# A change to a kernel

A Trainium2 kernel in raw Bass. Each change is traced through the code before it is run; then its result is given, and at the end why.

## The inputs

From the reference program:

~~~python
D_MODEL = 2048
BATCH = 1
SEQ = 256
DEPTH = 1
HEAD_DIM = 128
N_HEADS_TOTAL = D_MODEL // HEAD_DIM
N_HEADS_A = N_HEADS_TOTAL // 2
N_HEADS_B = N_HEADS_TOTAL - N_HEADS_A
DIFF_QK_DIM = HEAD_DIM // 2
WIDTH_A = N_HEADS_A * HEAD_DIM
WIDTH_B = N_HEADS_B * HEAD_DIM
MIX_WIDTH = WIDTH_A + WIDTH_B
IN_PROJ_WIDTH = 3 * WIDTH_A + 3 * WIDTH_B
DILATED_PATTERNS = ((128, 1), (512, 4), (2048, 16))
D_FF = -(-8 * D_MODEL // (3 * 256)) * 256
ROPE_THETA = 10000.0
RMS_EPS = 1e-6
Q_BLOCK = 128
CHUNK = 64
ROPE_THETA_2 = 500000.0
N_MEM = 256
EPS = 1e-6
MLA_HEADS = 8
MLA_NOPE = 128
MLA_ROPE = 64
MLA_V = 128
MLA_Q_LORA = 512
MLA_KV_LORA = 256
DSA_HEADS = 8
DSA_HEAD_DIM = 128
DSA_ROT = DSA_HEAD_DIM // 4
IDX_HEADS = 16
IDX_DIM = 64
IDX_ROT = IDX_DIM // 4
TOPK_MAX = 256
X_HEADS = 4
X_HEAD_DIM = 128
D_FF_2 = 4 * D_MODEL
MIX_WIDTH_2 = MLA_HEADS * MLA_V + DSA_HEADS * DSA_HEAD_DIM
D_IN = int(sum(IN_SPLITS))
_drawn_inputs = setup_inputs
def setup_inputs(seed=0):
    out = dict(first_inputs(seed))
    for name, value in second_inputs(seed + 1).items():
        if name != "x":
            out[name + "_2"] = value
    return out
def setup_inputs(seed=0):
    import zlib
    import numpy as np
    out = dict(_drawn_inputs(seed))
    spreads = {}
    factors = {'g_out_a': 2.715,
     'lambda_q1': 2.81,
     'lambda_k1': 8.0,
     'lambda_q2': 8.0,
     'g_subln_b': 3.432,
     'g_mix_2': 2.994,
     'g_cq_2': 8.0,
     'g_ckv_2': 8.0,
     'g_cross_2': 8.0,
     'g_mem_2': 8.0,
     'g_mlp_2': 9.739,
     'g_final_2': 7.868}
    for name, (base, spread) in spreads.items():
        noise = np.random.default_rng([zlib.crc32(name.encode()), seed]).standard_normal(out[name].shape)
        drawn = base * np.exp(spread * noise) if base else spread * noise
        out[name] = __import__('jax').numpy.asarray(drawn.astype(out[name].dtype))
    for name, factor in factors.items():
        out[name] = (out[name] * factor).astype(out[name].dtype)
    return out
~~~

## The kernel

This version passes the check below. Parts that the changes do not touch are left out, as marked.

~~~python
import numpy as np
import concourse.bass as bass
from concourse import mybir
F32 = mybir.dt.float32
F32R = mybir.dt.float32r
I32 = mybir.dt.int32
ALU = mybir.AluOpType
ACT = mybir.ActivationFunctionType
AX = mybir.AxisListType.X
P = 128
S = 256
MT = S // P
D = 2048
KD = D // P
DFF1, DFF2 = 5632, 8192
IN1, IN2 = 6144, 5008
BANK = 512
RAW, SPLIT = 8, 4
TILE = 1024
# ... lines 20 to 25 left out
KB = 1024
# ... lines 27 to 36 left out
O_CQ, O_CKV, O_KR, O_QD, O_KD, O_VD, O_QI, O_KI, O_WI = 0, 512, 768, 832, 1856, 2880, 3904, 4928, 4992
# ... lines 38 to 54 left out
    def __init__(self, sem, step=1):
        self.sem, self.step, self.n, self.values, self.counted = sem, step, 0, {}, False
    def next(self, *name):
        self.n += self.step
        self.values[name] = self.n
        return self.sem, self.step
    def at(self, *name):
        return self.sem, self.values[name] if self.counted else 1
# ... lines 63 to 69 left out
def build(nc, a, out):
# ... lines 71 to 73 left out
    for name, size in (("raw", 32 * KB), ("whi", 16 * KB), ("wlo", 16 * KB), ("x", 16 * KB), ("h", 32 * KB),
                       ("big", 64 * KB), ("acc", 16 * KB), ("rope", 8 * KB), ("mem", 8 * KB), ("small", 7 * KB + 256)):
        plan[name] = (at_, size)
        at_ += size
    def sb(name, region, off, shape, dt=F32):
        start, size = plan[region]
# ... lines 80 to 86 stand in the diff
    h_both = sb("h_both", "h", 0, [2, KD, S], F32R)
    h_hi, h_lo = h_both[:, 0, :, :], h_both[:, 1, :, :]
    acc = [sb(f"ada_acc{i}", "acc", 8 * KB * i, [D]) for i in range(2)]
    kxT = sb("cross_kT", "mem", 0, [4, S])
    vx = sb("cross_v", "mem", 4 * KB, [MT, 512])
# ... lines 92 to 128 left out
    hid2 = sb("hidden2_T", "big", 0, [DFF2 // P, S])
    sg1 = sb("silu_gate", "big", 58 * KB, [MT, BANK])
    up_lo = [sb(f"up_low_part{i}", "acc", 8 * KB * i, [4, S]) for i in range(2)]
    up_sum = [sb(f"up_sum{i}", "acc", 8 * KB * i + 4 * KB, [4, S]) for i in range(2)]
    row_root = sb("root_in_all_rows", "mem", 0, [S])
    root_diag = sb("root_diagonals", "mem", KB, [MT, P])
    ones_up = sb("ones_for_root", "mem", 2 * KB, [P])
    src_hi = [sb(f"src_hi{i}", "rope", KB * i, [S], F32R) for i in range(4)]
    src_lo = [sb(f"src_lo{i}", "rope", 4 * KB + KB * i, [S], F32R) for i in range(4)]
# ... lines 138 to 144 stand in the diff
    ang = sb("angles", "h", 3 * KB, [MT, NROT])
    rnd = sb("turns", "h", 5 * KB, [MT, NROT])
    angr = sb("reduced", "h", 7 * KB, [2, MT, NROT])
    lamv = sb("lambda_rows", "h", 10 * KB, [4, 64])
    sil_t = sb("silu_tmp", "h", 11 * KB, [KD])
    post_tmp = [sb(f"post_tmp{m}", "big", (24 + 8 * m) * KB, [D]) for m in range(MT)]
    half_junks = [sb(f"half_junk{m}", "h", (24 + 4 * m) * KB, [TILE]) for m in range(MT)]
# ... lines 152 to 174 left out
    KM = [mla_k0[:, :, :], pj[:, :, O_QD + 512:O_QD + 1024]]
    VM = [mla_v0[:, :, :], pj[:, :, O_KD + 512:O_KD + 1024]]
    QM = [pj[:, :, O_VD:O_VD + 512], pj[:, :, O_VD + 512:O_VD + 1024]]
# ... lines 178 to 188 left out
    ps = nc.alloc_psum_tensor("ps", [P, 8, BANK], F32)
    def r32(ap):
        return ap.bitcast(F32)
    weights = []
    def col_tiles(w, nk, c0, width=BANK):
        n0 = len(weights)
        for j in range(nk // 2):
            rows = w[2 * j * P:(2 * j + 2) * P, c0:c0 + width]
            weights.append((rows.rearrange("(k p) n -> p k n", p=P), width))
        return n0
    def row_tiles(w, *orders):
        n0 = len(weights)
        for half, order in enumerate(orders):
            for kt in order:
                weights.append((w[kt * P:(kt + 1) * P, half * TILE:(half + 1) * TILE], 0))
        return n0
# ... lines 205 to 224 left out
    def slot_2(kind, i, w, nk, c0, width=BANK):
# ... lines 226 to 247 left out
    slot2_at = {n0 - BEAT2: x for x, (_, _, n0, _, _) in enumerate(SLOTS2)}
    slot2_of = {n - BEAT2: x for x, (_, _, n0, nk, _) in enumerate(SLOTS2) for n in range(n0, n0 + nk // 2)}
    IN2_X = {i: x for x, (kind, i, _, _, _) in enumerate(SLOTS2) if kind == "in2"}
    QB_X = {i: x for x, (kind, i, _, _, _) in enumerate(SLOTS2) if kind == "qb"}
    QX_ORDER = [(0, 0), (0, 1), (1, 0), (0, 2), (0, 3), (1, 1), (1, 2), (1, 3)]
    N_QX = len(weights)
    for half, j in QX_ORDER:
# ... lines 255 to 262 stand in the diff
    ACC_OF = (0, None, 1, 1, 0, 1)
    ada_at = {n: [] for n in range(N_END)}
    ADA_FIRST = [0, 1, 2, 3, 4, 5]
    for i in range(6, 64):
        ada_at[(i - 6) // 2].append(i)
# ... lines 268 to 274 left out
    IN_LAST = (4, 12, 20, 28)
# ... lines 276 to 288 left out
    BANKS = {"attn": ((0, 2), (4, 6)), "ffn": ((0, 6), (2, 4)), "mix": ((0, 2), (4, 6)), "cross": ((0, 2), (4, 6)), "mlp": ((0, 4), (2, 6))}
# ... lines 290 to 296 left out
    w_fetch, ada_fetch = {}, {}
    def fetch_weight(n):
        w_fetch[n] = len(fetches)
# ... lines 300 to 302 left out
        fetches.append(("ada", i))
    for i in ADA_FIRST[:4]:
        fetch_ada(i)
    fetch_weight(0)
    for i in ADA_FIRST[4:]:
# ... lines 308 to 317 stand in the diff
        return signals[-1]
    s_raw = [signal(f"s_raw{r}", 16) for r in range(RAW)]
    s_parc, s_park, s_parl, s_par, s_parg, s_mem, s_x, s_gfin, s_out = (signal(n, 16) for n in ("s_par_c", "s_par_k", "s_par_l", "s_par", "s_par_g", "s_mem", "s_x", "s_gfin", "s_out"))
    s_hi, s_lo, s_mm, s_ada = (signal(n) for n in ("s_hi", "s_lo", "s_mm", "s_ada"))
    s_srch, s_srcl = signal("s_src_hi"), signal("s_src_lo")
    s_v, s_a, s_g = signal("s_vector_own"), signal("s_scalar_own"), signal("s_pool_own")
    s_vec2, s_half, s_one, s_ones, s_ct, s_c, s_colt, s_cols, s_sile, s_sil1, s_lam, s_lame, s_ang, s_trig = (
        signal(n) for n in ("s_vec2_zeroed", "s_minus_half", "s_one", "s_ones", "s_c_transposed", "s_c", "s_cols_transposed", "s_cols", "s_silu_exp", "s_silu",
                            "s_lambda_sums", "s_lambda_exp", "s_angles", "s_trig"))
# ... lines 327 to 334 left out
        signal(n) for n in ("s_qk_transposed", "s_qk_copied", "s_scores", "s_maxima", "s_exps", "s_weights", "s_p_transposed",
                            "s_p_copied", "s_pv", "s_out_vector", "s_out_scalar"))
# ... lines 337 to 339 left out
    s_y, s_yf, s_xa, s_half0 = signal("s_rows_done"), signal("s_rows_read"), signal("s_x_added"), signal("s_first_half_read")
    s_ge, s_gm, s_um, s_hidt, s_hide = (signal(n) for n in ("s_gate_exp", "s_gate_product", "s_up_product", "s_hidden_transposed", "s_hidden_copied"))
    s_upr, s_ups, s_uph = signal("s_up_low_part"), signal("s_up_sum"), signal("s_up_squared")
    s_rdg, s_rsp, s_rrow = signal("s_root_diagonals"), signal("s_root_spread"), signal("s_root_rows")
    s_twv, s_twt, s_twc = signal("s_keys_twice"), signal("s_keys_transposed"), signal("s_keys_copied")
    s_qit, s_qie, s_ixs, s_ixr, s_ixv = (signal(n) for n in ("s_idx_q_transposed", "s_idx_q_copied", "s_idx_scores", "s_idx_relu", "s_idx_summed"))
    s_ltv, s_ltt, s_lth, s_ltl = (signal(n) for n in ("s_latents", "s_latents_transposed", "s_latents_hi", "s_latents_lo"))
# ... lines 347 to 352 stand in the diff
    for g in range(4):
        QT, KT = (w[:, :].rearrange("p (u n) -> p u n", u=4) for w in work1[:2])
        qk = lambda base, g=g: [(mu * S + m * P, proj[:, m, base + 512 * mu + P * g:base + 512 * mu + P * (g + 1)]) for mu in range(2) for m in range(MT)]
        units.append(dict(
            name=f"B{g}", p=1, par=g % 2, diff=True, normed=True, nkts=(1, 2), scale=64 ** -0.5, buf=work1, q=qk(3072), k=qk(4096),
# ... lines 358 to 398 left out
    def mix2_parts(kt, n=1):
# ... lines 400 to 424 left out
    def sync_program(Y):
# ... lines 426 to 429 left out
        for f, (kind, i) in enumerate(fetches):
# ... lines 431 to 441 left out
            if kind == "w":
                src, width = weights[i]
                dst = raw[r][:, 0:2 * width].rearrange("p (k n) -> p k n", k=src.shape[1]) if width else raw[r][:, :]
                if i in w_also:
                    also, c0 = w_also[i]
                    Y.dma_start(dst[:, :, c0:width], also).then_inc(*s_raw[r].next(f))
                    dst = dst[:, :, 0:c0]
            elif i < 64:
                _, c, kt = ADA[i]
                src = a["w_ada"][0][kt * P:(kt + 1) * P, 0:2 * D].rearrange("p (t n) -> p t n", t=2)[:, :, c * BANK:(c + 1) * BANK]
                dst = raw[r][:, :].rearrange("p (t n) -> p t n", t=2)
            else:
                part, kt, half = ADA[i]
# ... lines 455 to 461 left out
        for b in range(2):
            for c in range(2):
                Y.wait_ge(*(s_fin.at(1, 1, b) if c else s_fina.at(1, b)))
                c0 = c * TILE + b * BANK
                Y.dma_start(out[0, P:S, c0:c0 + BANK], x[:, 1, c0:c0 + BANK]).then_inc(*s_out.next(1, c, b))
        Y.wait_ge(*s_out.now())
    def pool_program(G):
# ... lines 469 to 487 left out
        def rows(name, slot):
            for m in range(MT):
                G.wait_ge(*s_sqs.at(name, m))
                root(slot + m, 1, 1.0 / D, name, m)
        rows("x", 0)
        rows("mem", 2)
        def own(ins):
            ins.then_inc(*s_g.next())
            G.wait_ge(*s_g.now())
# ... lines 497 to 527 left out
        G.wait_ge(*s_sqs.at("final", 1, 0))
        G.wait_ge(*s_sqs.at("final", 1, 1, 0))
        own(G.tensor_tensor(sq[:, s0:s0 + 1], sq[:, s0:s0 + 1], sq[:, s0 + 2:s0 + 3], ALU.add))
        G.wait_ge(*s_sqs.at("final", 1, 1, 1))
        own(G.tensor_tensor(sq[:, s0:s0 + 1], sq[:, s0:s0 + 1], sq[:, LAST_SLOT:LAST_SLOT + 1], ALU.add))
        root(s0, 1, 1.0 / D, "final", 1)
    def tensor_program(T):
# ... lines 535 to 538 left out
        def products(dst, ah, al, bh, bl, first, last):
            T.matmul(dst, ah, bh, start=first, stop=False)
            T.matmul(dst, al, bh, start=False, stop=False)
            return T.matmul(dst, ah, bl, start=False, stop=last)
        def col_tile(n, j, nk, b0, hi, lo, between=None):
            width = weights[n][1]
            T.wait_ge(*s_lo.at(n))
            wh, wl = whi[n % SPLIT], wlo[n % SPLIT]
            for kk in range(2):
                k, c = 2 * j + kk, slice(kk * width, (kk + 1) * width)
                for m in range(MT):
                    c_m = slice(m * P, (m + 1) * P)
                    ins = products(ps[:, b0 + m, 0:width], hi[:, k, c_m], lo[:, k, c_m], wh[:, c], wl[:, c], k == 0, k == nk - 1)
                    if kk == 1 and m == 1:
                        ins.then_inc(*s_mm.next(n))
                    if between:
                        between(2 * kk + m)
        def half_tile(name, n, half, hi, lo, ms, first, last, columns=(0, 1)):
            wh, wl = whi[n % SPLIT], wlo[n % SPLIT]
            for m in ms:
                for i in columns:
# ... lines 560 to 566 stand in the diff
                    ready(c)
                T.wait_ge(*s_lo.at(n0 + c))
                ins = half_tile(name, n0 + c, 1, *parts(c), (0,), c == nk, c == 2 * nk - 1)
            ins.then_inc(*s_y.next(name, 0))
# ... lines 571 to 589 stand in the diff
                ins = T.transpose(ps[:, b + k // 2, (k % 2) * S + m * P:(k % 2) * S + (m + 1) * P], x[:, m, (4 * g + k) * P:(4 * g + k + 1) * P], ident[:, :])
            ins.then_inc(*s_nt.next(i, g, m))
        def second_blocks(i, j):
            if j == 0:
                for m in range(MT):
                    T.wait_ge(*s_xa.at(i - 1, m, 1))
# ... lines 596 to 599 left out
        def ada_sums(part, bank, quarters=(0, 1, 2, 3)):
            for q in quarters:
                if q == 0:
                    T.wait_ge(*s_ada.at(PART_AT[part] + 31))
                for k in range(4 * q, 4 * q + 4):
                    ins = T.matmul(ps[:, bank, k:k + 1], acc[ACC_OF[part]][:, k * P:(k + 1) * P], one[:, :], start=True, stop=True)
                if q == 3:
                    ins.then_inc(*s_adat.next(part))
# ... lines 608 to 647 left out
        def unit_p(u):
            sc = u["buf"][2:]
            n_out, step = (2, 2) if u["diff"] else (4, 1)
            for t in range(MT):
                nk = u["nkts"][t] * P
                T.wait_ge(*s_pr.at(u["name"], t))
                for kt in range(u["nkts"][t]):
                    for i in range(n_out):
                        c0 = i * step * nk + kt * P
# ... lines 657 to 669 left out
        def unit_pv_turned(u):
            b0 = 4 * u["p"]
            for t in range(MT):
                T.wait_ge(*s_pe.at(u["name"], t))
                pT = u["buf"][1 - t][:, :].rearrange("p (k n) -> p k n", k=2)
                for i in range(4):
                    c0 = (i % 2) * S + t * P
# ... lines 677 to 722 left out
        for n in range(40):
            between = None
            if n - 2 in IN_LAST:
                between = lambda q, c=IN_LAST.index(n - 2): q > 1 and ada_block_sums(c, q - 2)
            if n - 3 in IN_LAST:
                between = lambda q, c=IN_LAST.index(n - 3): q < 2 and ada_block_sums(c, q + 2)
# ... lines 729 to 807 left out
        def ffn_sums(half, quarters=range(4)):
# ... lines 809 to 817 left out
        def ffn_transposes(m, pairs):
            for j in pairs:
                for k in range(2):
                    for r in (range(MT) if m == "both" else (m,)):
                        c0 = k * S + r * P if m == "both" else k * P
                        ins = T.transpose(ps[:, FFN_BANKS[m][j], c0:c0 + P], norm_x[r][:, (2 * j + k) * P:(2 * j + k + 1) * P], ident[:, :])
                ins.then_inc(*s_nt.next(H_FFN, m, j))
        def ffn_first(j, m):
# ... lines 826 to 828 left out
            wh, wl = whi[n % SPLIT], wlo[n % SPLIT]
# ... lines 830 to 911 left out
        def latents(kind):
            bank, blocks = (4, (4, 5)) if kind == "kv" else (4, range(4))
# ... lines 914 to 966 left out
        for t in range(-24, N_WO2 - BEAT2):
            kind, i, n0, nk, _ = SLOTS2[slot2_of[t]]
# ... lines 969 to 1001 left out
        def quad_tile(n, half, j, between):
            T.wait_ge(*s_lo.at(n))
            wh, wl = whi[n % SPLIT], wlo[n % SPLIT]
# ... lines 1005 to 1036 left out
        def ox_tile(c):
            T.wait_ge(*s_lo.at(N_OX + c))
            half_tile("cross", N_OX + c, 0, *ox_parts(c), range(MT), c == 0, c == 3).then_inc(*s_mm.next(N_OX + c))
        for q, (half, j) in enumerate(QX_ORDER):
# ... lines 1041 to 1054 left out
        T.wait_ge(*s_lo.at(N_OX + 1))
# ... lines 1056 to 1058 left out
        half_tile("cross", N_OX + 1, 0, *ox_parts(1), (1,), False, False).then_inc(*s_mm.next(N_OX + 1))
# ... lines 1060 to 1062 left out
        def first_blocks():
            for m in range(MT):
                T.wait_ge(*s_xa.at(3, m, 0))
# ... lines 1066 to 1069 left out
        def up_tile(n, j, banks):
            T.wait_ge(*s_lo.at(n))
            wh, wl = whi[n % SPLIT], wlo[n % SPLIT]
# ... lines 1073 to 1077 left out
            ins.then_inc(*s_mm.next(n))
        for i in range(DFF2 // BANK):
            for j in range(8):
                if i == 0:
                    T.wait_ge(*s_hl.at(H_UP, max(j, 1)))
                    if j == 0:
                        T.wait_ge(*s_xa.at(3, 0, 1))
# ... lines 1085 to 1087 left out
                elif j == 0:
                    T.wait_ge(*s_ups.at(i - 2))
                up_tile(N_UP2[i] + j, j, UP_BANKS[i % 2])
                if i == 0:
                    second_blocks(H_UP, j)
                if i == 0 and j == 7:
                    T.wait_ge(*s_hl.at(H_UP, 7))
# ... lines 1095 to 1113 stand in the diff
        def post(b0, dst, width, *name):
            A.activation(dst, ps[:, b0:b0 + 2, 0:width], ACT.Copy).then_inc(*s_post.next(*name))
        def h_group(i, g, pairs, gain, shift, xT=None, halves=(0, 1)):
            for n in halves:
                k = 4 * g + 2 * n
                if n == 0 and xT is None:
# ... lines 1120 to 1144 left out
        def ffn_square(m, c):
            A.wait_ge(*s_xa.at(0, m, c))
            square(x_half(m, c), (0, 6)[c] + m, norm_x[m][:, c * TILE:(c + 1) * TILE], "ffn", m, c)
        def ffn_scaled(m):
            A.wait_ge(*s_rsq.at("ffn", m))
            A.activation(norm_x[m][:, TILE:], x[:, m, TILE:], ACT.Copy, scale=sq2[:, m:m + 1]).then_inc(*s_nxa.next(H_FFN, m))
        def source(name, c, n0, srcT):
            if c >= 4:
                A.wait_ge(*s_mm.at(n0 + c - 4))
            A.activation(src_hi[c % 4][:, :], srcT[:, c % (srcT.shape[1]), :], ACT.Copy).then_inc(*s_srch.next(name, c))
        def x_square(i, name, m, c, junk):
            A.wait_ge(*s_xa.at(i, m, c))
            A.wait_ge(*s_sqs.now())
            square(x_half(m, c), X_SLOT[name] + 2 * c + m, junk, name, m, c)
        def y_square(name, m, c, n0, nk, junk):
            A.wait_ge(*(s_mm.at(n0 + nk - 1) if c == 0 else s_y.at(name, 0) if m == 0 else s_mm.at(n0 + 2 * nk - 1)))
# ... lines 1161 to 1167 left out
        def unit_step(u, step):
            name, b0 = u["name"], 4 * u["p"]
            QT, KT, sc0, sc1 = u["buf"]
            if step == 1:
                last = "r" if "qr" in u else "k" if u["k"] else "q"
                A.wait_ge(*s_qkt.at(name, "q"))
                A.activation(QT[:, :].rearrange("p (b n) -> p b n", b=2), ps[:, b0:b0 + 2, :], ACT.Copy).then_inc(*s_qke.next(name, "done" if last == "q" else "q"))
                if u["k"]:
                    A.wait_ge(*s_qkt.at(name, "k"))
                    A.activation(KT[:, :].rearrange("p (b n) -> p b n", b=2), ps[:, b0 + 2:b0 + 4, :], ACT.Copy).then_inc(*s_qke.next(name, "done" if last == "k" else "k"))
                if last == "r":
                    A.wait_ge(*s_qkt.at(name, "r"))
                    A.activation(qrT[:, :, :].rearrange("p j n -> p (j n)"), ps[:, b0, :], ACT.Copy).then_inc(*s_qke.next(name, "done"))
# ... lines 1181 to 1343 left out
        nk = DFF1 // P
# ... lines 1345 to 1360 left out
        def post_2(x):
            kind, i, _, _, width = SLOTS2[x]
# ... lines 1363 to 1370 left out
            else:
                g, c0 = i // 2, 2 * P * (i % 2)
                heads = ps[:, b0:b0 + 2, 0:width].rearrange("p m (h n) -> p m h n", h=2)
                first, second = (KM[g], VM[g]) if kind == "kvb" else (QM[g], None)
                A.activation(first[:, :, c0:c0 + 2 * P].rearrange("p m (h n) -> p m h n", h=2), heads[:, :, :, 0:P], ACT.Copy)
                second = second[:, :, c0:c0 + 2 * P].rearrange("p m (h n) -> p m h n", h=2) if kind == "kvb" else qr[:, :, 2 * i:2 * i + 2, :]
# ... lines 1377 to 1390 left out
        def latent_square(m, i):
            c0, w = ((O_CQ, 512), (O_CKV, 256))[i]
# ... lines 1393 to 1441 left out
        for c in range(29):
            ahead(min(N_WO2 + c + 3, N_WO2 + 31))
            if c == 0:
                A.wait_ge(*s_mm.at(N_WO2 - 1))
# ... lines 1446 to 1451 left out
        def cross_post(u):
            A.wait_ge(*s_mm.at(N_QX + (4, 7)[u["g"]]))
            c0 = 2 * u["g"] * P
            scaled_post(6 * u["g"], qx[:, :, c0:c0 + 2 * P], 2 * P, "cross", "qx", u["g"])
        def cross_q(u):
            A.wait_ge(*s_qkt.at(u["name"], "q"))
            A.activation(u["qT"][:, 0:2 * S], ps[:, u["bank"], :], ACT.Copy).then_inc(*s_qke.next(u["name"], "done"))
# ... lines 1459 to 1464 left out
        def cross_p(u, t):
            A.wait_ge(*s_pt.at(u["name"], t))
            A.activation(u["pT"][t][:, 0:4 * P], ps[:, u["bank"] + t, :], ACT.Copy).then_inc(*s_pe.next(u["name"], t))
        def cross_o(u):
            A.wait_ge(*s_o.at(u["name"], 1))
            A.activation(ox_hi[:, 2 * u["g"]:2 * u["g"] + 2, :].rearrange("p k n -> p (k n)"), ps[:, u["bank"], :], ACT.Copy).then_inc(*s_oxh.next(u["g"]))
# ... lines 1471 to 1502 left out
        def up_low(i):
            A.wait_ge(*s_mm.at(N_UP2[i] + 7))
            if i > 1:
                A.wait_ge(*s_ups.at(i - 2))
            for a in range(2):
                ins = A.activation(up_lo[i % 2][:, 2 * a:2 * a + 2, :], up_half(i, a, S), ACT.Copy)
            ins.then_inc(*s_upr.next(i))
# ... lines 1510 to 1515 stand in the diff
                if i == 0 and j in (1, 2):
                    h_group(H_UP, 1 + j, X_BANKS[H_UP], g_mlp, None)
                if i == 0 and j in (3, 4):
# ... lines 1519 to 1525 stand in the diff
                        A.activation(row_root[:, :], ps[:, 2, 0:S], ACT.Copy).then_inc(*s_rrow.next())
                    up_low(i - 1)
# ... lines 1528 to 1545 stand in the diff
        A.wait_ge(*s_fin.at("xg", 0))
        A.activation(x_half(0, 0), xg[:, 0, :], ACT.Copy, scale=root(0)).then_inc(*s_fina.next(0))
        for b in range(2):
            A.wait_ge(*s_xa.at(4, 1, 1, b))
            A.wait_ge(*s_sqs.now())
            square(last_piece(b)[0], (X_SLOT["final"] + 3, LAST_SLOT)[b], out_junk[1][:, 0:BANK], "final", 1, 1, b)
        A.wait_ge(*s_rsq.at("final", 1))
        A.wait_ge(*s_fin.at("xg", 1))
        for b in range(2):
            c_b = slice(b * BANK, (b + 1) * BANK)
            A.activation(x[:, 1, c_b], xg[:, 1, c_b], ACT.Copy, scale=root(1)).then_inc(*s_fina.next(1, b))
# ... lines 1557 to 1566 stand in the diff
            V.wait_ge(*s_raw[f % RAW].at(f))
            dst = acc[ACC_OF[part]][:, half * TILE:(half + 1) * TILE]
            src, c = raw[f % RAW][:, :], sil[:, kt:kt + 1]
            if kt == 0:
                V.wait_ge(*(s_adat.at("in", 3) if part in (2, 4) else s_adat.at(2) if part == 3 else s_adat.at("ffn", 1)))
                V.tensor_scalar(dst, src, c, None, ALU.mult).then_inc(*s_ada.next(i))
            else:
                V.wait_ge(*s_ada.at(i - 2))
                V.scalar_tensor_tensor(dst, src, c, dst, ALU.mult, ALU.add).then_inc(*s_ada.next(i))
        def ada_block(i):
            _, c, kt = ADA[i]
            f = ada_fetch[i]
            V.wait_ge(*s_raw[f % RAW].at(f))
# ... lines 1580 to 1584 left out
            else:
                V.wait_ge(*s_ada.at(i - 2))
                V.scalar_tensor_tensor(dst, src, w, dst, ALU.mult, ALU.add).then_inc(*s_ada.next(i))
# ... lines 1588 to 1594 left out
        def first_gain(c):
            V.wait_ge(*s_adat.at("in", c))
            bank, k = 6 + c % 2, 4 * c
            V.tensor_tensor(mod[:, k:k + 4], ps[:, bank, 0:4], cols[:, C_BADA + k:C_BADA + k + 4], ALU.add)
            own(V.tensor_tensor(mod[:, 16 + k:20 + k], ps[:, bank, 4:8], cols[:, C_BADA + 16 + k:C_BADA + 20 + k], ALU.add))
            V.scalar_tensor_tensor(gsc[:, k:k + 4], mod[:, 16 + k:20 + k], 1.0, cols[:, C_GPRE + k:C_GPRE + k + 4], ALU.add, ALU.mult).then_inc(*s_gsc.next("in", c))
            V.wait_ge(*s_gsc.at("in", c))
        def own(ins):
            ins.then_inc(*s_v.next())
            V.wait_ge(*s_v.now())
        def modulation(part, bank):
            V.wait_ge(*s_adat.at(part))
            V.tensor_tensor(mod[:, part * 16:part * 16 + 16], ps[:, bank, 0:KD], cols[:, C_BADA + part * 16:C_BADA + part * 16 + 16], ALU.add).then_inc(*s_mod.next(part))
        def gate_diagonal(part, gcol, step):
            if step == 0:
                V.wait_ge(*s_mod.at(part))
                own(V.tensor_tensor(gsc[:, :], mod[:, part * 16:part * 16 + 16], cols[:, gcol:gcol + 16], ALU.mult))
            else:
                V.tensor_tensor(diag[part][:, :, :], ident[:, :].unsqueeze(1).to_broadcast([P, KD, P]),
                                gsc[:, :].unsqueeze(2).to_broadcast([P, KD, P]), ALU.mult).then_inc(*s_diag.next(part))
# ... lines 1615 to 1650 left out
        def source(name, c, srcT):
            V.wait_ge(*s_srch.at(name, c))
            V.tensor_tensor(src_lo[c % 4][:, :], srcT[:, c % (srcT.shape[1]), :], r32(src_hi[c % 4][:, :]), ALU.subtract).then_inc(*s_srcl.next(name, c))
        def x_add(i, name, m, c, n0, nk):
            V.wait_ge(*(s_mm.at(n0 + nk - 1) if c == 0 else s_y.at(name, 0) if m == 0 else s_mm.at(n0 + 2 * nk - 1)))
            V.tensor_tensor(in_banks(x_half(m, c)), in_banks(x_half(m, c)), y_half(name, m, c), ALU.add).then_inc(*s_xa.next(i, m, c))
# ... lines 1657 to 1661 left out
        def gate_rest(i, name, m, first, between=None):
# ... lines 1663 to 1906 left out
        nk = DFF1 // P
# ... lines 1908 to 1940 left out
        def latents(i, kind):
            for m in range(MT):
                c0, w = ((O_CQ, 512), (O_CKV, 256))[i]
# ... lines 1944 to 1959 left out
        def mla_rope(g, m):
            if m == 0:
                V.wait_ge(*s_post.at("b2", QB_X[2 * g + 1]))
            part = qr[:, m, 4 * g:4 * g + 4, :]
# ... lines 1964 to 2031 left out
            own(V.tensor_copy(sc, ps[:, u["bank"] + t, :]))
            own(V.tensor_reduce(c, sc.rearrange("p (u n) -> p u n", u=2), AX, ALU.max))
            V.tensor_scalar(c, c, -u["scale"], None, ALU.mult).then_inc(*s_ng.next(u["name"], t))
        def cross_sums(u, t):
# ... lines 2036 to 2039 left out
            V.tensor_tensor(sc, sc, r.unsqueeze(2).to_broadcast([P, 2, S]), ALU.mult).then_inc(*s_pr.next(u["name"], t))
        def cross_o(u):
            V.wait_ge(*s_oxh.at(u["g"]))
            hi, lo = (part[:, 2 * u["g"]:2 * u["g"] + 2, :].rearrange("p k n -> p (k n)") for part in (ox_hi, ox_lo))
            V.tensor_tensor(lo, ps[:, u["bank"], :], r32(hi), ALU.subtract).then_inc(*s_oxl.next(u["g"]))
# ... lines 2045 to 2071 left out
        def up_sums(i):
# ... lines 2073 to 2078 left out
            ins.then_inc(*s_ups.next(i))
        def up_positive(i):
            u = up_sum[i % 2]
            V.wait_ge(*s_rrow.at())
            V.wait_ge(*s_ups.at(i))
            V.scalar_tensor_tensor(u[:, :, :], u[:, :, :], 0.0, row_root[:, :].unsqueeze(1).to_broadcast([P, 4, S]), ALU.max, ALU.mult).then_inc(*s_uph.next(i))
        for i in range(DFF2 // BANK):
            for j in range(8):
                low(N_UP2[i] + j + ((1, 1, 2, 2, 2, 2, 2, 2)[j] if i == 0 else 2))
# ... lines 2088 to 2094 stand in the diff
                        V.wait_ge(*s_rsq.at("mlp", m))
                        ins = V.tensor_scalar(root_diag[:, m, :], ident[:, :], sq2[:, X_SLOT["mlp"] + m:X_SLOT["mlp"] + m + 1], None, ALU.mult)
                    ins.then_inc(*s_rdg.next())
                if i and j == 1:
                    up_sums(i - 1)
                if i and j == 2:
# ... lines 2101 to 2119 stand in the diff
            cols_b, bank = last_piece(b)
            V.wait_ge(*(s_mm.at(N_END - 1) if b else s_y.at("mlp", 1)))
            V.tensor_tensor(cols_b, cols_b, bank, ALU.add).then_inc(*s_xa.next(4, 1, 1, b))
        V.wait_ge(*s_rsq.at("final", 1))
        for b in range(2):
            cols_b, _ = last_piece(b)
            V.scalar_tensor_tensor(cols_b, cols_b, root(1), g_row[:, TILE + b * BANK:TILE + (b + 1) * BANK], ALU.mult, ALU.mult).then_inc(*s_fin.next(1, 1, b))
# ... lines 2127 to 2155 left out
~~~

## The check

Each version is built for the chip and then run in the instruction-level simulator with its race detector on. The run must end, and the outputs must be finite and agree with the reference within bounds. A version can fail by a data race, a semaphore race, a deadlock, NaN or inf, wrong values, a read of memory that it has not written, or a refusal by the build. The simulator fills memory that was never written with NaN and refuses most reads of bytes that still belong to an earlier tile.

## Change 1, to the kernel above

~~~diff
--- before.py
+++ after.py
@@ -80,7 +80,8 @@
         n = 4 * int(np.prod(shape))
         assert off + n <= size, (name, off, n, size)
         return nc.alloc_sbuf_tensor_at(name, [P] + list(shape), dt, offset=start + off)
-    raw = [sb(f"raw{r}", "raw", 4 * KB * r, [TILE]) for r in range(RAW)]
+    raw_all = sb("raw", "raw", 0, [RAW, TILE])
+    raw = [raw_all[:, r, :] for r in range(RAW)]
     whi = [sb(f"whi{r}", "whi", 4 * KB * r, [TILE], F32R) for r in range(SPLIT)]
     wlo = [sb(f"wlo{r}", "wlo", 4 * KB * r, [TILE], F32R) for r in range(SPLIT)]
     x = sb("x_res", "x", 0, [MT, D])
@@ -138,7 +139,9 @@
     gated = sb("gated_first_half", "acc", 0, [MT, TILE])
     x_junk = [sb(f"x_junk{m}", "big", (24 + 4 * m) * KB, [TILE]) for m in range(MT)]
     out_junk = [sb(f"out_junk{m}", "acc", (8 + 4 * m) * KB, [TILE]) for m in range(MT)]
-    xg = sb("x_gained", "h", 0, [MT, TILE])
+    xg = sb("x_gained", "mem", 0, [MT, TILE])
+    b_sum = sb("weight_block_sums", "mem", 0, [4, BANK])
+    a_sum = sb("row_block_sums", "h", 28 * KB, [4, P])
     vec1 = sb("vec_rows1", "h", 0 * KB, [P])
     vec2 = sb("vec_rows2", "h", 1 * KB, [P])
     inv = sb("inv_freq", "h", 2 * KB, [NROT])
@@ -255,8 +258,26 @@
         weights.append((a["w_q_cross_2"][0][4 * j * P:(4 * j + 4) * P, half * S:(half + 1) * S].rearrange("(k p) n -> p k n", p=P), BANK))
     N_OX = row_tiles(a["w_o_cross_2"][0], range(4), range(4))
     N_UP2 = [col_tiles(a["w_up_2"][0], KD, i * BANK) for i in range(DFF2 // BANK)]
-    N_D2 = row_tiles(a["w_down_2"][0], range(DFF2 // P), range(DFF2 // P))
+    N_D2 = len(weights)
+    SEVEN = (3, 7, 11, 15, 19, 23, 27)
+    D2 = []
+    for half in range(2):
+        for q in range(DFF2 // P // 2):
+            row_tiles(a["w_down_2"][0], *([[]] * half + [(2 * q, 2 * q + 1)]))
+            if q in SEVEN:
+                D2 += [(half, SEVEN.index(q), part) for part in range(4)]
+                weights += [(None, 0), (None, 0)]
+            else:
+                D2 += [(half, None, 2 * q), (half, None, 2 * q + 1)]
     N_END = len(weights)
+    D2_HALF, D2_ALL = [half for half, _, _ in D2].index(1), len(D2)
+    assert N_END == N_D2 + D2_ALL
+    D2_AT = {(half, s, part): i for i, (half, s, part) in enumerate(D2) if s is not None}
+    D2_SRC = [i for i, (_, s, part) in enumerate(D2) if s is None or part in (0, 3)]
+    SRC_SLOT = {i: k % 4 for k, i in enumerate(D2_SRC)}
+    SRC_WAS = {i: D2_SRC[k - 4] for k, i in enumerate(D2_SRC) if k >= 4}
+    a_hi = [sb(f"row_sums_hi{s}", "h", 4 * KB * s, [4, P], F32R) for s in range(len(SEVEN))]
+    a_lo = [sb(f"row_sums_lo{s}", "h", 4 * KB * s + 2 * KB, [4, P], F32R) for s in range(len(SEVEN))]
     ADA = [(None, c, kt) for c in range(4) for kt in range(KD)]
     ADA += [(part, kt, half) for part in range(2, 6) for kt in range(KD) for half in range(2)]
     PART_AT = {part: 32 * part for part in range(2, 6)}
@@ -308,10 +329,34 @@
         fetch_ada(i)
     fetch_weight(1)
     for n in range(N_END):
-        if n + 2 < N_END:
+        if n + 2 < N_END and weights[n + 2][0] is not None:
             fetch_weight(n + 2)
         for i in ada_at[n]:
             fetch_ada(i)
+    def pair_blocks(half, s):
+        r = w_fetch[N_D2 + D2_AT[half, s, 0]] % RAW
+        assert r % 2 == 0 and w_fetch[N_D2 + D2_AT[half, s, 1]] % RAW == r + 1
+        return raw_all[:, r:r + 2, :].rearrange("p r (b n) -> p (r b) n", b=2)
+    def weight_source(n):
+        half, s, part = D2[n - N_D2] if n >= N_D2 else (0, None, 0)
+        if s is None:
+            return raw[w_fetch[n] % RAW][:, 0:2 * weights[n][1] or TILE]
+        rb = pair_blocks(half, s)
+        return (rb[:, 0:4:2, :], rb[:, 3, :], b_sum[:, 0:2, :], b_sum[:, 2:4, :])[part]
+    def weight_part(ring, n):
+        t = ring[n % SPLIT]
+        if n >= N_D2 and D2[n - N_D2][1] is not None:
+            return t[:, 0:BANK] if D2[n - N_D2][2] == 1 else t[:, :].rearrange("p (b n) -> p b n", b=2)
+        return t[:, 0:2 * weights[n][1] or TILE]
+    def row_source(i):
+        _, s, part = D2[i]
+        if s is None:
+            return hid2[:, part, :], slice(0, S)
+        kt = 2 * SEVEN[s]
+        return (hid2[:, kt:kt + 2, 0:P], slice(0, S)) if part == 0 else (hid2[:, kt + 1, P:S], slice(0, P))
+    def row_part(ring, i):
+        part = ring[SRC_SLOT[i]][:, row_source(i)[1]]
+        return part.rearrange("p (k n) -> p k n", k=2) if D2[i][1] is not None and D2[i][2] == 0 else part
     signals = []
     def signal(name, step=1):
         signals.append(Signal(nc.alloc_semaphore(name), step))
@@ -347,6 +392,8 @@
     s_kept = signal("s_dsa_0_kept")
     s_oxh, s_oxl = signal("s_cross_o_hi"), signal("s_cross_o_lo")
     s_fin, s_fina = signal("s_final_rows"), signal("s_final_rows_a")
+    s_bsum, s_asum, s_ash, s_asl = signal("s_weight_sums"), signal("s_row_sums"), signal("s_row_sums_hi"), signal("s_row_sums_lo")
+    s_fixe, s_fix = signal("s_first_product_copied"), signal("s_products_read")
     def two(f):
         return [f(i, m) for i in range(4) for m in range(MT)]
     units = []
@@ -560,7 +607,7 @@
                     c, c_m = slice(i * BANK, (i + 1) * BANK), slice(m * P, (m + 1) * P)
                     ins = products(ps[:, BANKS[name][half][m] + i, :], hi[:, c_m], lo[:, c_m], wh[:, c], wl[:, c], first, last)
             return ins
-        def row_ends(name, n0, nk, parts, between=None, ready=None, in_pieces=False):
+        def row_ends(name, n0, nk, parts, between=None, ready=None):
             ends = range(2 * nk - 4, 2 * nk)
             for c in ends:
                 if ready:
@@ -571,19 +618,15 @@
             if between:
                 between()
             for c in ends:
-                if in_pieces and c == 2 * nk - 1:
-                    half_tile(name, n0 + c, 1, *parts(c), (1,), False, True, (0,)).then_inc(*s_y.next(name, 1))
-                    half_tile(name, n0 + c, 1, *parts(c), (1,), False, True, (1,)).then_inc(*s_mm.next(n0 + c))
-                else:
-                    half_tile(name, n0 + c, 1, *parts(c), (1,), c == nk, c == 2 * nk - 1).then_inc(*s_mm.next(n0 + c))
-        def ring_stage(name, n0, nk, hook, in_pieces=False):
+                half_tile(name, n0 + c, 1, *parts(c), (1,), c == nk, c == 2 * nk - 1).then_inc(*s_mm.next(n0 + c))
+        def ring_stage(name, n0, nk, hook):
             parts = lambda c: (src_hi[c % 4], src_lo[c % 4])
             for c in range(2 * nk - 4):
                 hook(c)
                 T.wait_ge(*s_srcl.at(name, c))
                 T.wait_ge(*s_lo.at(n0 + c))
                 half_tile(name, n0 + c, c // nk, *parts(c), range(MT), c % nk == 0, c % nk == nk - 1).then_inc(*s_mm.next(n0 + c))
-            row_ends(name, n0, nk, parts, None, lambda c: T.wait_ge(*s_srcl.at(name, c)), in_pieces)
+            row_ends(name, n0, nk, parts, None, lambda c: T.wait_ge(*s_srcl.at(name, c)))
         def x_transposes(i, g, m):
             b = X_BANKS[i][g][0]
             for k in range(4):
@@ -1095,19 +1138,68 @@
                     T.wait_ge(*s_rdg.at())
                     T.matmul(ps[:, 2, 0:S], ones_up[:, :], root_diag[:, :, :].rearrange("p m n -> p (m n)"), start=True, stop=True).then_inc(*s_rsp.next())
         T.wait_ge(*s_ups.at(14))
-        def last_hidden2(c):
-            if c == DFF2 // P:
-                T.wait_ge(*s_ups.at(15))
-        ring_stage("mlp", N_D2, DFF2 // P, last_hidden2, True)
+        def seven_products(i):
+            half, s, part = D2[i]
+            n = N_D2 + i
+            wh, wl = whi[n % SPLIT], wlo[n % SPLIT]
+            own_, other = BANKS["mlp"][half], BANKS["mlp"][1 - half]
+            if i in SRC_SLOT:
+                T.wait_ge(*s_srcl.at("mlp", i))
+                rows = lambda c: (src_hi[SRC_SLOT[i]][:, c * P:(c + 1) * P], src_lo[SRC_SLOT[i]][:, c * P:(c + 1) * P])
+            sums = lambda k: (a_hi[s][:, k, :], a_lo[s][:, k, :])
+            if part == 0:
+                if s == 0:
+                    if half == 0:
+                        T.wait_ge(*s_ups.at(15))
+                    else:
+                        for m in range(MT):
+                            T.wait_ge(*s_xa.at(4, m, 0))
+                todo = [(rows(0), 0, other[0], True), (rows(1), 1, own_[0], False)]
+            elif part == 1:
+                T.wait_ge(*s_asl.at(s))
+                todo = [(sums(3), 0, own_[0] + 1, False)]
+            elif part == 2:
+                todo = [(sums(1), 0, other[1] + 1, True), (sums(0), 1, other[1], True)]
+            else:
+                todo = [(sums(2), 0, other[0] + 1, True), (rows(0), 1, own_[1], False)]
+            T.wait_ge(*s_lo.at(n))
+            for (ah, al), b, bank, apart in todo:
+                c = slice(b * BANK, (b + 1) * BANK)
+                ins = products(ps[:, bank, :], ah, al, wh[:, c], wl[:, c], apart and s == 0, apart and s == len(SEVEN) - 1)
+            ins.then_inc(*s_mm.next(n))
+        d2_parts = lambda i: (src_hi[SRC_SLOT[i]], src_lo[SRC_SLOT[i]])
+        for i in range(D2_ALL - 4):
+            half, s, _ = D2[i]
+            n = N_D2 + i
+            if i == D2_HALF:
+                T.wait_ge(*s_fix.at(0))
+            if s is not None:
+                seven_products(i)
+                continue
+            T.wait_ge(*s_srcl.at("mlp", i))
+            T.wait_ge(*s_lo.at(n))
+            half_tile("mlp", n, half, *d2_parts(i), range(MT), i in (0, D2_HALF), i == D2_HALF - 1).then_inc(*s_mm.next(n))
+        for i in range(D2_ALL - 4, D2_ALL):
+            T.wait_ge(*s_srcl.at("mlp", i))
+            T.wait_ge(*s_lo.at(N_D2 + i))
+            ins = half_tile("mlp", N_D2 + i, 1, *d2_parts(i), (0,), False, i == D2_ALL - 1)
+        ins.then_inc(*s_y.next("mlp", 0))
+        for i in range(D2_ALL - 4, D2_ALL - 1):
+            half_tile("mlp", N_D2 + i, 1, *d2_parts(i), (1,), False, False).then_inc(*s_mm.next(N_D2 + i))
+        half_tile("mlp", N_END - 1, 1, *d2_parts(D2_ALL - 1), (1,), False, True, (0,)).then_inc(*s_y.next("mlp", 1))
+        half_tile("mlp", N_END - 1, 1, *d2_parts(D2_ALL - 1), (1,), False, True, (1,)).then_inc(*s_mm.next(N_END - 1))
     def scalar_program(A):
         def ahead(to, state=[0]):
             for n in range(state[0], min(to, N_END - 1) + 1):
-                f = w_fetch[n]
-                A.wait_ge(*s_raw[f % RAW].at(f))
+                half, s, part = D2[n - N_D2] if n >= N_D2 else (0, None, 0)
+                if s is not None and part > 1:
+                    A.wait_ge(*s_bsum.at(half, s))
+                else:
+                    for f in [w_fetch[n]] + ([w_fetch[n + 1]] if s is not None and part == 0 else []):
+                        A.wait_ge(*s_raw[f % RAW].at(f))
                 if n >= SPLIT:
                     A.wait_ge(*s_mm.at(n - SPLIT))
-                size = 2 * weights[n][1] or TILE
-                A.activation(whi[n % SPLIT][:, 0:size], raw[f % RAW][:, 0:size], ACT.Copy).then_inc(*s_hi.next(n))
+                A.activation(weight_part(whi, n), weight_source(n), ACT.Copy).then_inc(*s_hi.next(n))
             state[0] = max(state[0], to + 1)
         def square(src, slot, junk, *name):
             A.activation(junk, src, ACT.Square, accum_out=sq[:, slot:slot + 1]).then_inc(*s_sqs.next(*name))
@@ -1510,6 +1602,20 @@
         def hidden_square(i):
             A.wait_ge(*s_uph.at(i))
             A.activation(hid2[:, 4 * i:4 * i + 4, :], up_sum[i % 2][:, :, :], ACT.Square).then_inc(*s_hide.next(2, i))
+        def row_hi(i):
+            if i in SRC_SLOT:
+                if i in SRC_WAS:
+                    A.wait_ge(*s_mm.at(N_D2 + SRC_WAS[i]))
+                A.activation(row_part(src_hi, i), row_source(i)[0], ACT.Copy).then_inc(*s_srch.next("mlp", i))
+            half, s, part = D2[i]
+            if half == 0 and s is not None and part == 1:
+                A.wait_ge(*s_asum.at(s))
+                A.activation(a_hi[s][:, :, :], a_sum[:, :, :], ACT.Copy).then_inc(*s_ash.next(s))
+        def first_product(half):
+            last = N_D2 + D2_AT[half, len(SEVEN) - 1, 3]
+            A.wait_ge(*s_mm.at(last))
+            A.wait_ge(*s_lo.at(last))
+            A.activation(b_sum[:, 0, :], ps[:, BANKS["mlp"][1 - half][0], :], ACT.Copy).then_inc(*s_fixe.next(half))
         for i in range(DFF2 // BANK):
             for j in range(8):
                 ahead(N_UP2[i] + j + ((1, 1, 2, 2, 3, 3, 3, 3)[j] if i == 0 else 3))
@@ -1519,7 +1625,7 @@
                     x_square(3, "mlp", j - 3, 1, x_junk[j - 3][:, :])
                 if i == 15 and j > 5:
                     A.wait_ge(*s_hide.at(2, 14))
-                    source("mlp", j - 6, N_D2, hid2)
+                    row_hi(j - 6)
                 if i and j == 0:
                     if i == 1:
                         A.wait_ge(*s_rsp.at())
@@ -1528,18 +1634,20 @@
                 if i and j == 3:
                     hidden_square(i - 1)
         up_low(15)
-        nk = DFF2 // P
-        for c in range(2 * nk - 3):
-            if c + 2 < 2 * nk:
-                source("mlp", c + 2, N_D2, hid2)
+        for c in range(D2_ALL - 3):
+            if c + 2 < D2_ALL:
+                row_hi(c + 2)
             ahead(min(N_D2 + c + 3, N_END - 1))
+            for half in range(2):
+                if c == D2_AT[half, len(SEVEN) - 1, 3] + 1:
+                    first_product(half)
             if c == 3:
                 hidden_square(15)
                 A.wait_ge(*s_hide.at(2, 15))
                 A.dma_start(g_row[:, :], a["g_final_2"].rearrange("(o d) -> o d", o=1).to_broadcast([P, D])).then_inc(*s_gfin.next())
-            if c in (nk + 4, nk + 5):
-                x_square(4, "final", c - nk - 4, 0, out_junk[c - nk - 4][:, :])
-        source("mlp", 2 * nk - 1, N_D2, hid2)
+            if c in (D2_HALF + 4, D2_HALF + 5):
+                x_square(4, "final", c - D2_HALF - 4, 0, out_junk[c - D2_HALF - 4][:, :])
+        row_hi(D2_ALL - 1)
         root = lambda m: sq2[:, X_SLOT["final"] + m:X_SLOT["final"] + m + 1]
         x_square(4, "final", 0, 1, out_junk[0][:, :])
         A.wait_ge(*s_rsq.at("final", 0))
@@ -1557,10 +1665,49 @@
     def vector_program(V):
         def low(to, state=[0]):
             for n in range(state[0], min(to, N_END - 1) + 1):
-                size = 2 * weights[n][1] or TILE
+                half, s, part = D2[n - N_D2] if n >= N_D2 else (0, None, 0)
+                if s is not None and part == 0:
+                    weight_sums(half, s)
                 V.wait_ge(*s_hi.at(n))
-                V.tensor_tensor(wlo[n % SPLIT][:, 0:size], raw[w_fetch[n] % RAW][:, 0:size], r32(whi[n % SPLIT][:, 0:size]), ALU.subtract).then_inc(*s_lo.next(n))
+                V.tensor_tensor(weight_part(wlo, n), weight_source(n), r32(weight_part(whi, n)), ALU.subtract).then_inc(*s_lo.next(n))
             state[0] = max(state[0], to + 1)
+        def weight_sums(half, s):
+            rb = pair_blocks(half, s)
+            for part in range(2):
+                f = w_fetch[N_D2 + D2_AT[half, s, part]]
+                V.wait_ge(*s_raw[f % RAW].at(f))
+            own(V.tensor_tensor(b_sum[:, 0:2, :], rb[:, 0:4:3, :], rb[:, 1:2, :].to_broadcast([P, 2, BANK]), ALU.add))
+            own(V.tensor_tensor(b_sum[:, 2, :], b_sum[:, 0, :], rb[:, 3, :], ALU.add))
+            V.tensor_tensor(b_sum[:, 3, :], b_sum[:, 2, :], rb[:, 2, :], ALU.add).then_inc(*s_bsum.next(half, s))
+        def row_sums(s):
+            kt = 2 * SEVEN[s]
+            own(V.tensor_tensor(a_sum[:, 0:2, :], hid2[:, kt, :].rearrange("p (m n) -> p m n", m=2), hid2[:, kt:kt + 2, P:S], ALU.subtract))
+            own(V.tensor_tensor(a_sum[:, 2, :], a_sum[:, 1, :], hid2[:, kt, 0:P], ALU.subtract))
+            V.tensor_tensor(a_sum[:, 3, :], a_sum[:, 2, :], hid2[:, kt + 1, 0:P], ALU.add).then_inc(*s_asum.next(s))
+        def row_lo(i):
+            half, s, part = D2[i]
+            if half == 0 and s is not None and part == 0:
+                row_sums(s)
+            if i in SRC_SLOT:
+                V.wait_ge(*s_srch.at("mlp", i))
+                V.tensor_tensor(row_part(src_lo, i), row_source(i)[0], r32(row_part(src_hi, i)), ALU.subtract).then_inc(*s_srcl.next("mlp", i))
+            if half == 0 and s is not None and part == 1:
+                V.wait_ge(*s_ash.at(s))
+                V.tensor_tensor(a_lo[s][:, :, :], a_sum[:, :, :], r32(a_hi[s][:, :, :]), ALU.subtract).then_inc(*s_asl.next(s))
+        def products_added(half, step):
+            other = BANKS["mlp"][1 - half]
+            c0 = half * TILE
+            first, second = (x[:, :, c0 + b * BANK:c0 + (b + 1) * BANK] for b in range(2))
+            if step == 0:
+                V.wait_ge(*s_fixe.at(half))
+                own(V.tensor_tensor(b_sum[:, 1, :], ps[:, other[0] + 1, :], b_sum[:, 0, :], ALU.add))
+                own(V.tensor_tensor(b_sum[:, 2, :], ps[:, other[1], :], b_sum[:, 1, :], ALU.add))
+            elif step == 1:
+                own(V.tensor_tensor(second, second, ps[:, other[1] + 1:other[1] + 2, :].to_broadcast([P, MT, BANK]), ALU.add))
+                V.tensor_tensor(second, second, b_sum[:, 1:3, :], ALU.subtract).then_inc(*s_fix.next(half))
+            else:
+                V.wait_ge(*s_fix.at(half))
+                own(V.tensor_tensor(first, first, b_sum[:, 0:3:2, :], ALU.add))
         def ada(i):
             part, kt, half = ADA[i]
             f = ada_fetch[i]
@@ -2088,7 +2235,7 @@
                 if i == 0 and j in (1, 2):
                     h_group(H_UP, 1 + j, X_BANKS[H_UP], g_mlp, None)
                 if i == 15 and j > 5:
-                    source("mlp", j - 6, hid2)
+                    row_lo(j - 6)
                 if i == 0 and j == 5:
                     V.memset(ones_up[:, :], 1.0)
                     for m in range(MT):
@@ -2101,19 +2248,22 @@
                     up_positive(i - 1)
         up_sums(15)
         up_positive(15)
-        nk = DFF2 // P
-        for c in range(2 * nk - 2):
-            source("mlp", c + 2, hid2)
+        for c in range(D2_ALL - 2):
+            row_lo(c + 2)
             low(min(N_D2 + c + 2, N_END - 1))
-            if c in (nk + 1, nk + 2):
-                x_add(4, "mlp", c - nk - 1, 0, N_D2, nk)
-            if c in (nk + 6, nk + 7):
-                m = c - nk - 6
+            if c in (D2_HALF + 1, D2_HALF + 2):
+                x_add(4, "mlp", c - D2_HALF - 1, 0, N_D2, D2_HALF)
+            for half in range(2):
+                step = c - D2_AT[half, len(SEVEN) - 1, 3] - 2
+                if 0 <= step < 3:
+                    products_added(half, step)
+            if c in (D2_ALL - 5, D2_ALL - 4):
+                m = c - D2_ALL + 5
                 V.wait_ge(*s_gfin.at())
                 V.wait_ge(*s_sqs.at("final", m, 0))
                 V.tensor_tensor(xg[:, m, :], x_half(m, 0), g_row[:, 0:TILE], ALU.mult).then_inc(*s_fin.next("xg", m))
         root = lambda m: sq2[:, X_SLOT["final"] + m:X_SLOT["final"] + m + 1]
-        x_add(4, "mlp", 0, 1, N_D2, nk)
+        x_add(4, "mlp", 0, 1, N_D2, D2_HALF)
         V.wait_ge(*s_rsq.at("final", 0))
         V.scalar_tensor_tensor(x_half(0, 1), x_half(0, 1), root(0), g_row[:, TILE:], ALU.mult, ALU.mult).then_inc(*s_fin.next(0, 1))
         for b in range(2):
~~~

### Trace

1. The hunks in order:
- `raw` becomes eight views of `raw_all`, at the same bytes.
- `xg` moves from region h to mem 0. `b_sum` (8 KB) also sits at mem 0, and `a_sum` (2 KB) at h 28 KB.
- The down weights get the schedule `D2`, with seven special pairs per half. `a_hi`/`a_lo` take h 0..28 KB.
- Fetches skip None weights. `pair_blocks`, `weight_source`, `weight_part`, `row_source` and `row_part` are new.
- New semaphores are `s_bsum, s_asum, s_ash, s_asl, s_fixe, s_fix`.
- `in_pieces` leaves `row_ends` and `ring_stage`.
- The tensor engine gets `seven_products` over PSUM banks 0..7.
- The scalar engine gets `row_hi`, `first_product` and a new `ahead`.
- The vector engine gets `weight_sums`, `row_sums`, `row_lo` and `products_added`, with shifted x_add and xg positions.

2. Schedule counts. Per half there are 25*2 + 7*4 = 78 entries, so D2_HALF=78 and D2_ALL=156. `row_tiles` adds two weights and the None pair adds two, so the `N_END` assert holds. D2_AT[0,0,0]=6, D2_AT[0,6,·]=66..69 and D2_AT[1,6,·]=144..147. The last four entries, 152..155, are plain. In `D2_SRC` they are four consecutive entries, so they take four distinct slots.

3. Does `assert r % 2 == 0` hold? Each pair adds two fetches, so parity is fixed by w_fetch[N_D2]. There are 64+128=192 ada fetches, and the visible stages contribute even counts (8 per col tile of KD, 2*nk per row stage). Some slot lists are left out, so this closes on printed counts only. No printed line makes it odd.

4. Is the algebra right? Blocks: rb0=B11, rb1=B12, rb2=B21, rb3=B22.
- `a_sum`: a0=A11-A21, a1=A21-A22, a2=a1-A11, a3=a2+A12.
- `b_sum`: b0=B11+B12, b1=B22+B12, b2=b0+B22, b3=b2+B21.
- Products: P1=A11B11 to other[0]; P2=A12B21 to own[0]; P3=a3·B22 to own[0]+1; P5=a1·b0 to other[1]+1; P7=a0·b1 to other[1]; P6=a2·b2 to other[0]+1; P4=A22·b3 to own[1].
- First columns, row 0: P2+P1 = C11. Row 1: P4+P1+P6+P7. Its A11 terms cancel, A21 leaves B11 and A22 leaves B21.
- Second columns, row 0: P3+P5-(P1+P6) gives A11B12+A12B22. Row 1: P5-(P1+P6+P7) gives A21B12+A22B22.
The identities hold, and `b_sum[:, 1:3, :]` picks exactly P1+P6 and P1+P6+P7.

5. PSUM accumulation. The `other` banks get start only at s==0, one group per bank; own banks start at i=0 or 78 through `half_tile`. The Trainium skill's PSUM page says `first_mm` clears bits over the whole bank and written quadrants. No bank holds two groups at once, so no partial sum is lost.

6. When do the `other` banks become free? In half 0 they are 2,3,6,7. `T.wait_ge(*s_ups.at(15))` at i=6 precedes them, the same wait that formerly guarded half 1's use. Before i=78, `s_fix.at(0)` follows the vector reads of other[0]+1, other[1] and other[1]+1, and the scalar read through `s_fixe`. In half 1 they are 0,1,4,5. At i=84 both `s_xa.at(4, m, 0)` are waited, covering x_add's reads.

7. Could `s_fix` or `s_xa` stall in a cycle? Scalar c=70 runs row_hi(72) and ahead(73), which needs mm 69, then `first_product(0)`. That needs mm 69 and lo 69, and vector did lo 69 at c=67. Vector c=71 needs hi 73, already issued, then takes s_fixe. c=72 signals s_fix(0) and needs hi 74, which needs mm 70. The tensor engine is free until 78. x_add at c=79 needs mm 77, and c=80 needs hi 82, which needs mm 78; both come before i=84. No cycle.

8. First special pair, n0=6. Scalar c=3 issues hi 6 after both raw waits. Vector c=4 runs row_sums(0), waits srch 6 (scalar c=4, needing mm 2), runs weight_sums and then lo 6. Scalar c=5 row_hi(7) waits s_asum(0), then ahead(8) waits s_bsum and mm 4. Vector c=5 waits s_ash(0). Each producer precedes its consumer. A middle pair repeats this offset; sources refill after `SRC_WAS`, for example i=9 after mm 3.

9. `b_sum` reuse. Is it overwritten while the scalar engine reads it? Vector passes s_hi(n0+3) before lo(n0+3), so scalar has finished before the next weight_sums. `first_product` waits `s_lo.at(last)`, hence vector's reads are done. Dependent vector sums use `own`. The last sum returns through s_bsum, the scalar engine and s_hi before vector reads block 3.

10. Does `b_sum` overrun `row_root`? The last reader is up_positive(15), on the vector queue before c=0; the first write is at c=4, behind the `own` waits of row_sums(0) in that same iteration, which cover it. `root_diag` and `ones_up` were consumed before s_rsp, which leads to s_rrow, which vector waits on. Closed.

11. Region h. `row_sums(0)` writes 28 KB onward after up_positive(15), whose `s_ups.at(15)` comes after the last up products. a_hi is written after s_asum. Regions end at 28 and 30 KB of 32. T reads the sums behind `s_asl.at(s)`, and half 1 reuses them unchanged. `a_sum` refills only after s_ash.

12. Does moved `xg` cover live `b_sum`? xg[0] is written at vector c=151, after products_added(1,2) in that same iteration with `own`. xg[1] follows at c=152. Its reader waits `s_fin`. The placement of `g_row` is left out.

13. Raw slots. The fetch release lines are left out. Raw r+1 block 0 is read by hi/lo of n0 and the third sum, all before lo(n0+1). Raw r is read by the first sum and by hi/lo of n0. A release on each weight's own s_lo would cover both.

14. `row_sums` reads hid2 ahead of its srch wait. kt reaches at most 55, block 13; earlier srch waits follow scalar's `s_hide.at(2, 14)`. Block 15 is never summed. Closed.

15. Operand legality. Each `tensor_tensor` in products_added has one PSUM input. F32R parts are written by ACT or DVE into F32R tensors, and shapes [P,2,512] and [P,2,128] match. Part 1 uses columns 0..511 only, with b=0.

16. The final stage. Products for half 1 run at c=149..151, before x_add(4,·,0,1) and the last pieces. For half 0 they run at c=71..73, before x_add at 79 and the squares at 82. `s_mm` still rises in order n, with 152..155 in the second pass.

17. Weighing: no fault was found. The riskiest access is half 1's reuse of banks 2,3,6,7, closed by `T.wait_ge(*s_fix.at(0))`; next is xg over b_sum, closed by vector order and `own`. The hidden raw release, `g_row` placement and fetch parity leave residual risk. The expected result is a pass.

Verdict before the run: it passes the check (chance of passing: 86 in 100).

### Result

The version passed the check. It also gave the right result on a Trainium2 chip.

## Why change 1 passed

A near version read memory that it had not written, or went out of bounds:

~~~text
RuntimeError: Attempt to read data for sbuf tensor raw_blocks_132 (id: 89) accessed memory that's potentially conflicting with
  - raw2_51 (line 82, 
~~~

From that version to this one:

~~~diff
--- before.py
+++ after.py
@@ -81,5 +81,6 @@
         assert off + n <= size, (name, off, n, size)
         return nc.alloc_sbuf_tensor_at(name, [P] + list(shape), dt, offset=start + off)
-    raw = [sb(f"raw{r}", "raw", 4 * KB * r, [TILE]) for r in range(RAW)]
+    raw_all = sb("raw", "raw", 0, [RAW, TILE])
+    raw = [raw_all[:, r, :] for r in range(RAW)]
     whi = [sb(f"whi{r}", "whi", 4 * KB * r, [TILE], F32R) for r in range(SPLIT)]
     wlo = [sb(f"wlo{r}", "wlo", 4 * KB * r, [TILE], F32R) for r in range(SPLIT)]
@@ -140,5 +141,4 @@
     out_junk = [sb(f"out_junk{m}", "acc", (8 + 4 * m) * KB, [TILE]) for m in range(MT)]
     xg = sb("x_gained", "mem", 0, [MT, TILE])
-    raw_blocks = sb("raw_blocks", "raw", 0, [RAW // 2, 4, BANK])
     b_sum = sb("weight_block_sums", "mem", 0, [4, BANK])
     a_sum = sb("row_block_sums", "h", 28 * KB, [4, P])
@@ -337,5 +337,5 @@
         r = w_fetch[N_D2 + D2_AT[half, s, 0]] % RAW
         assert r % 2 == 0 and w_fetch[N_D2 + D2_AT[half, s, 1]] % RAW == r + 1
-        return raw_blocks[:, r // 2, :, :]
+        return raw_all[:, r:r + 2, :].rearrange("p r (b n) -> p (r b) n", b=2)
     def weight_source(n):
         half, s, part = D2[n - N_D2] if n >= N_D2 else (0, None, 0)
~~~

The easiest place to break is `pair_blocks`. It reads two neighbouring fetch slots as one block of four, while the DMAs fill them one slot at a time through `raw[r]`. This version allocates `raw_all = sb("raw", "raw", 0, [RAW, TILE])` once and makes `raw = [raw_all[:, r, :] for r in range(RAW)]` views of it. `pair_blocks` returns `raw_all[:, r:r + 2, :]` rearranged, so the bytes are read under the name that wrote them.

The near version had eight separate `raw{r}` tensors and laid `raw_blocks` over the same region. Nothing writes through `raw_blocks`. The message names exactly this pair: a read of `raw_blocks_132` conflicting with `raw2_51`. The rule is in the check's text and the message: most reads of bytes that still belong to another tensor are refused. The addresses agree, since slot r starts at 4 KB * r either way, so the refusal concerns ownership. The near version on a chip: not run.

The other new overlays, `b_sum`, `a_sum`, `a_hi`, `a_lo` and the moved `xg`, are written under their own names before they are read. Their order of use and reuse is kept by `own` and by signals such as `s_bsum`, `s_asum`, `s_hi`, `s_lo`, `s_ash`, `s_asl`, `s_fixe` and `s_fin`.

The trace in hindsight. The forecast was right. Steps 4 to 12 decided it: the recombination is exact, the banks are released by `s_ups.at(15)`, `s_fix.at(0)` and `s_xa`, and the overlays in mem and h are ordered. The risk shown by the near version was met only as "at the same bytes" in step 1; no step asked under which name `pair_blocks` reads.

Step 15 is false: "Each `tensor_tensor` in products_added has one PSUM input". Three of the five have one and two have none, which is still legal.

Steps 3, 12 and 13 rested on left-out lines (fetch parity, `g_row` placement, raw release). The built version settles the parity assert; the simulator pass and the correct chip result show no fault from the other two.

To carry over. When a change reads existing buffers through a wider or reshaped view, check that the read uses the tensor whose name the writers use; most reads through a second allocation that nothing has written are refused here even when every address matches.
